# A change to a kernel

A Trainium2 kernel in raw Bass. Each change is traced through the code before it is run; then its result is given, and at the end why.

## The inputs

From the reference program:

~~~python
D_MODEL = 1024
BATCH = 1
SEQ = 1024
DEPTH = 1
GRID_W = 64
CTX_LEN = 256
CHUNK = 128
GMLP_HEADS = 4
GMLP_W = D_MODEL // 2
GMLP_DH = GMLP_W // GMLP_HEADS
MLSTM_HEADS = 4
MLSTM_W = D_MODEL // 2
MLSTM_DH = MLSTM_W // MLSTM_HEADS
D_MIX = GMLP_W + MLSTM_W
CONV_W = 3
N_EXPERTS = 16
EC_FACTOR = 2
D_EXPERT = 2 * D_MODEL
EPS = 1e-6
U_COL = 0
VG_COL = GMLP_W
Q_COL = 2 * GMLP_W
O_COL = Q_COL + MLSTM_W
K_COL = O_COL + MLSTM_W
PROJ_W = K_COL + 2 * MLSTM_W + 4 * MLSTM_HEADS
kernel_name = 'hybrid_gmlp_mlstm_expert_choice_dit_block'
_drawn_inputs = setup_inputs
def setup_inputs(seed: int = 0) -> dict:
    key = jax.random.key(seed)
    ks = jax.random.split(key, 22)
    nrm = lambda k, shape, s: jax.random.normal(k, shape, jnp.float32) * s
    f_bias = jnp.linspace(3.0, 6.0, MLSTM_HEADS, dtype=jnp.float32)
    return {
        'x': nrm(ks[0], (BATCH, SEQ, D_MODEL), 1.0),
        'c': nrm(ks[1], (BATCH, D_MODEL), 1.0),
        'ctx': nrm(ks[2], (BATCH, CTX_LEN, D_MODEL), 1.0),
        'c_ctx': nrm(ks[3], (D_MODEL,), 1.0),
        'w_mod': nrm(ks[4], (DEPTH, D_MODEL, 6 * D_MODEL), 0.5 * D_MODEL ** -0.5),
        'b_mod': nrm(ks[5], (DEPTH, 6 * D_MODEL), 0.02),
        'norm_mix_g': 1.0 + nrm(ks[6], (DEPTH, D_MODEL), 0.02),
        'w_in': nrm(ks[7], (DEPTH, D_MODEL, PROJ_W), D_MODEL ** -0.5),
        'conv_q': nrm(ks[8], (DEPTH, CONV_W, MLSTM_W), CONV_W ** -0.5),
        'conv_k': nrm(ks[9], (DEPTH, CONV_W, MLSTM_W), CONV_W ** -0.5),
        'b_igate': nrm(ks[10], (DEPTH, 2, MLSTM_HEADS), 0.1),
        'b_fgate': f_bias + nrm(ks[11], (DEPTH, 2, MLSTM_HEADS), 0.1),
        'gmlp_ws': nrm(ks[12], (DEPTH, GMLP_HEADS, CHUNK, CHUNK), CHUNK ** -0.5),
        'gmlp_bs': 1.0 + nrm(ks[13], (DEPTH, GMLP_HEADS, CHUNK), 0.02),
        'mlstm_norm_g': 1.0 + nrm(ks[14], (DEPTH, MLSTM_W), 0.02),
        'w_out': nrm(ks[15], (DEPTH, D_MIX, D_MODEL), D_MIX ** -0.5),
        'norm_ffn_g': 1.0 + nrm(ks[16], (DEPTH, D_MODEL), 0.02),
        'w_router': nrm(ks[17], (DEPTH, D_MODEL, N_EXPERTS), D_MODEL ** -0.5),
        'w_gate_e': nrm(ks[18], (DEPTH, N_EXPERTS, D_MODEL, D_EXPERT), D_MODEL ** -0.5),
        'w_up_e': nrm(ks[19], (DEPTH, N_EXPERTS, D_MODEL, D_EXPERT), D_MODEL ** -0.5),
        'w_down_e': nrm(ks[20], (DEPTH, N_EXPERTS, D_EXPERT, D_MODEL), D_EXPERT ** -0.5),
        'final_g': 1.0 + nrm(ks[21], (D_MODEL,), 0.02),
    }
def setup_inputs(seed=0):
    import zlib
    import numpy as np
    out = dict(_drawn_inputs(seed))
    spreads = {}
    factors = {'ctx': 16.374,
     'norm_mix_g': 7.75,
     'b_igate': 64.0,
     'gmlp_bs': 8.0,
     'mlstm_norm_g': 8.0,
     'norm_ffn_g': 8.0,
     'final_g': 7.372}
    for name, (base, spread) in spreads.items():
        noise = np.random.default_rng([zlib.crc32(name.encode()), seed]).standard_normal(out[name].shape)
        drawn = base * np.exp(spread * noise) if base else spread * noise
        out[name] = jnp.asarray(drawn.astype(out[name].dtype))
    for name, factor in factors.items():
        out[name] = (out[name] * factor).astype(out[name].dtype)
    return out
~~~

## The kernel

This version passes the check below. Parts that the changes do not touch are left out, as marked.

~~~python
import math
import concourse.bass as bass
from contextlib import ExitStack
from concourse import mybir
ALU = mybir.AluOpType
ACT = mybir.ActivationFunctionType
AX = mybir.AxisListType
F32 = mybir.dt.float32
F32R = mybir.dt.float32r
BF16 = mybir.dt.bfloat16
U32 = mybir.dt.uint32
P = 128
# ... lines 13 to 15 left out
def hybrid_block(nc, x, c, ctx, c_ctx, w_mod, b_mod, norm_mix_g, w_in, conv_q, conv_k, b_igate, b_fgate,
                 gmlp_ws, gmlp_bs, mlstm_norm_g, w_out, norm_ffn_g, w_router, w_gate_e, w_up_e,
                 w_down_e, final_g, out, ffn_in, stream, modrows):
    D = x.shape[2]
    T = x.shape[1]
    TC = ctx.shape[1]
    KT = D // P
    NT = T // P
    NTC = TC // P
    NE = w_router.shape[2]
    CAP = 2 * T // NE
    H = gmlp_ws.shape[1]
    W = H * P
    DE = w_gate_e.shape[3]
    ROWS = 32 + H
    TA = TC + T
    V1 = P + 1
# ... lines 33 to 35 left out
    xf = x[0]
# ... lines 37 to 39 left out
    wout = w_out[0].rearrange("(k p) n -> p k n", p=P)
# ... lines 41 to 46 left out
    HW = W // 2
    HP = [K0, K0 + HW, V0, V0 + HW, W, W + HW, 0, HW, Q0, Q0 + HW, O0, O0 + HW]
    HALF = 512
    NH2 = T // HALF
    GROUPS = [("g", h, 0, 0) for h in range(NH2)] + [("k", ct, h, 0) for ct in range(2) for h in range(NH2)]
# ... lines 52 to 62 left out
    HP_LAST = [max(n for n, g in enumerate(GROUPS) if g[3] == i) for i in range(len(HP))]
    def pbank(g):
        return g if g < WAVE else (g - WAVE) % 4
    MSLOT = 2
    ESLOT = 4
    GUC = DE // W
    DK = KT * W // D
# ... lines 70 to 74 left out
    with es:
        BASE = 16512
        KB = 1024
        SMALL, G2R, RA, HT, YG, KTR, VTR, QVR, YMR, TAIL, TOP = (
            0, 2816, 6912, 39680, 105216, 121600, 137984, 158624, 175008, 191392, 212856)
        HS, SR, KN, WK = HT, HT + 16 * KB, HT + 32 * KB, HT + 48 * KB
        def at(off, name, shape, dt=F32):
            return nc.alloc_sbuf_tensor_at(name, shape, dt, offset=BASE + off)
# ... lines 83 to 91 left out
        def sem(name):
            return es.enter_context(nc.semaphore(name))
        sm = region(SMALL, G2R)
        ident = sm("ident", [P, P])
# ... lines 96 to 100 left out
        stat = sm("stat", [P, 4, 16])
# ... lines 102 to 104 left out
        epsc = sm("epsc", [P, 1])
# ... lines 106 to 118 left out
        ring = at(RA, "ring", [P, MSLOT, KT, W])
        hTr = at(HT, "hTr", [P, KT, T])
        hTl = at(HT, "hTl", [P, KT, T], F32R)
        hTh = at(HT + 32 * KB, "hTh", [P, KT, T], F32R)
        hcr = at(YG, "hcr", [P, KT, TC])
        hcl = at(YG, "hcl", [P, KT, TC], F32R)
        hch = at(YG + 8 * KB, "hch", [P, KT, TC], F32R)
        moda = [at(o, f"moda{n}", [P, KT, W]) for n, o in enumerate((HT + 32 * KB, HT + 48 * KB, KTR, QVR))]
        wgr = at(VTR, "wgr", [P, KT, P])
        wgl = at(VTR, "wgl", [P, KT, P], F32R)
        wgh = at(VTR + 4 * KB, "wgh", [P, KT, P], F32R)
        mrow = at(VTR + 8 * KB, "mrow", [2, MOD_A, W])
        xs = at(YMR, "xs", [P, 4, D])
        ygT = at(YG, "ygT", [P, H, T])
        kT = at(KTR, "kT", [P, H, T])
        vt = at(VTR, "vt", [P, NTC + NT, H, V1])
# ... lines 135 to 140 stand in the diff
        gi = rq("gi", [ROWS, TA])
        gf = rq("gf", [ROWS, TA])
        rI = rq("rI", [R64, P])
        rF = rq("rF", [R64, P])
        rN = rq("rN", [R64, P])
        rB = rq("rB", [R64, P])
# ... lines 147 to 166 left out
        bns = tl("bns", [P, NT, H, 6])
        mv = tl("mv", [P, NT, H, 2])
        mvg = tl("mvg", [P, NT, 2])
        rsd = tl("rsd", [P, NT, H])
# ... lines 171 to 186 left out
        mpn = tl("mpn", [1, 2 * H, NT])
        decn = tl("decn", [1, 2 * H, NT])
        hs = at(HS, "hs", [P, NT, H, P])
        sS = at(SR, "sS", [P, NT, H, P])
        kn = at(KN, "kn", [P, NT, H, P])
        wk = region(WK, YG)
# ... lines 193 to 207 stand in the diff
        eaff = ot("eaff", [P, NT, NE])
        lgT = ot("lgT", [NE, NT, P])
        srt = ot("srt", [P, 2, NT])
        affT = ot("affT", [64, T // 2])
        topv = ot("topv", [64, CAP])
# ... lines 213 to 216 left out
        xe = at(HS, "xe", [P, D])
        xeh = at(HS + 4 * KB, "xeh", [P, KT, P], F32R)
        xel = at(HS + 8 * KB, "xel", [P, KT, P], F32R)
        yw = at(HS + 12 * KB, "yw", [P, D])
# ... lines 221 to 234 left out
        ps = es.enter_context(nc.psum_tensor("ps", [P, 8, 512], F32))
# ... lines 236 to 246 left out
        hp_in = [sem(f"hp_in{i}") for i in range(2)]
# ... lines 248 to 259 left out
        a2_ready = sem("a2_ready")
# ... lines 261 to 272 left out
        pj_done = sem("pj_done")
# ... lines 274 to 294 left out
        kt_t = sem("kt_t")
# ... lines 296 to 298 left out
        f_done = sem("f_done")
        qk_done = sem("qk_done")
        qs_done = sem("qs_done")
        st_done = sem("st_done")
# ... lines 303 to 305 left out
        h_done = sem("h_done")
        su_done = sem("su_done")
        state_up = sem("state_up")
        hstat_ready = sem("hstat_ready")
        hroot_ready = sem("hroot_ready")
        hscale_ready = sem("hscale_ready")
        hn_ready = sem("hn_ready")
        hn_t = sem("hn_t")
# ... lines 314 to 319 stand in the diff
        ss2_ready = sem("ss2_ready")
        h2_ready = sem("h2_ready")
        x2_out = [sem(f"x2_out{i}") for i in range(2)]
        h2_out = [sem(f"h2_out{i}") for i in range(2)]
        h2_t = sem("h2_t")
# ... lines 325 to 336 left out
        e_in = [sem(f"e_in{i}") for i in range(ESLOT)]
# ... lines 338 to 365 left out
            def link(ins):
                n[0] += 1
                ins.then_inc(s, 1)
                eng.wait_ge(s, n[0])
            return link
        def two(a, b):
            return ps[:, a:b, :].rearrange("p b n -> p (b n)")
# ... lines 373 to 379 left out
        VROW = {}
# ... lines 381 to 386 left out
        HEAD_PE = "t0 t1 t2 t3 r0 t4 t5 c0 r1 t6 t7 t8 t9 c1 r2".split()
        HEAD_DVE = "t0 t1 t2 t3 t4 t5 r0 t6 t7 c0 t8 r1 t9 c1".split()
        STEPS = [(j, d) for j in range(NT) for d in range(2)]
        NS = len(STEPS)
        NSU = NS - 2
        def chunk(s):
# ... lines 393 to 398 stand in the diff
        def ctx_col(d, n):
            a = 3 * R64 + n * ROWS + 32 * d
            return cols[:, a:a + H]
        def num_view(b):
            return ps[:, 4 + b, 0:2 * V1].rearrange("p (a v) -> p a v", v=V1)
        XS_TURNS = [len(range(i, NTC + NT, 4)) for i in range(4)]
        block = es.enter_context(nc.Block())
        @block.gpsimd
        def _(pool):
            link = chain(pool, pool_step)
            for t in range(4):
                src = cf[t * P:(t + 1) * P, :] if t < NTC else xf[(t - NTC) * P:(t - NTC + 1) * P, :]
                pool.dma_start(xs[:, t, :], src).then_inc(x_in[t], 16)
# ... lines 412 to 425 left out
            for n in range(4):
                src = w_in[0][:, G0 + H * n:G0 + H * (n + 1)].rearrange("(k p) n -> p k n", p=P)
                pool.dma_start(wgr[:, :, 32 * n:32 * n + H], src).then_inc(gates_in, 16)
                b = (b_igate, b_fgate)[n // 2][0, n % 2].rearrange("(h a) -> h a", a=1)
                pool.dma_start(gbias[32 * n:32 * n + H, :], b).then_inc(gates_in, 16)
            for t in range(4, NTC + NT):
                pool.wait_ge(xt_ready, t - 3)
                pool.dma_start(xs[:, t % 4, :], xf[(t - NTC) * P:(t - NTC + 1) * P, :]).then_inc(x_in[t % 4], 16)
# ... lines 434 to 442 left out
            pool.wait_ge(xt_ready, NTC + NT)
# ... lines 444 to 453 left out
            pool.wait_ge(pj_done, GAT["gc", 0, 0] + 1)
            pool.memset(vt[:, :, :, P:V1], 1.0).then_inc(consts_in, 1)
# ... lines 456 to 461 left out
            pool.dma_start(modrows.rearrange("a (i n) -> (a i) n", n=W), macc[0:MOD_B, 0, :]).then_inc(modrows_out, 16)
            pool.wait_ge(cols_ready, 1)
            pool.wait_ge(pj_free, GAT["v", NT - 1, 1] + 1)
            for s in range(NSU):
                d, c0 = STEPS[s][1], chunk(s)
                if s >= 2:
                    pool.wait_ge(su_done, s - 1)
                else:
# ... lines 470 to 485 stand in the diff
            for i in range(2):
                pool.wait_ge(h2_out[i], 16 * (NT // 2))
                pool.wait_ge(x2_out[i], 16 * (NT // 2))
            def gather(e):
                pool.sem_inc(pool_turn, 1)
# ... lines 491 to 493 left out
            def scatter(e):
                pool.wait_ge(yw_done, e + 1)
                pool.sem_inc(pool_turn, 1)
                pool.indirect_dma_start(
                    out=stream, out_offset=bass.IndirectOffsetOnAxis(ap=idx_e[:, 1:2], axis=0),
                    in_=yw[:, :], in_offset=None, compute_op=ALU.add).then_inc(added, 16)
# ... lines 500 to 522 left out
        def _(sp):
            def half_piece(i):
                if i >= 2:
                    sp.wait_ge(pj_done, HP_LAST[i - 2] + 1)
                sp.dma_start(hpr[i % 2][:], win[:, :, HP[i]:HP[i] + HW]).then_inc(hp_in[i % 2], 16)
            def mod_piece(n):
                a = MOD_ORDER[n] * W
                sp.dma_start(moda[n][:], wmod[:, :, a:a + W]).then_inc(mod_in[n], 16)
            sp.wait_ge(x_in[1], 16)
            mod_piece(0)
            sp.wait_ge(x_in[3], 16)
# ... lines 534 to 538 left out
            sp.wait_ge(pj_free, NH2)
            for n, t in enumerate((gi, gf)):
                for d in range(2):
                    r = n * 2 * H + d * H
                    sp.dma_start(ffn_in[r:r + H, :], t[32 * d:32 * d + H, TC:TA]).then_inc(gst_out, 16)
            sp.wait_ge(gst_out, 64)
            for n, t in enumerate((rI, rF)):
                src = ffn_in[n * 2 * H:(n + 1) * 2 * H, :].rearrange("r (c t) -> (r c) t", t=P)
# ... lines 547 to 555 stand in the diff
                if m < 2 * GUC:
                    w, c0 = (w_gate_e, w_up_e)[m % 2], m // 2 * W
                    src = w[0][e, :, c0:c0 + W].rearrange("(k p) n -> p k n", p=P)
                    dst = eslot(m % ESLOT)
                else:
                    r0 = (m - 2 * GUC) * DK * P
                    src = w_down_e[0][e, r0:r0 + DK * P, :].rearrange("(k p) n -> p k n", p=P)
# ... lines 563 to 572 stand in the diff
            with sp.Fori(1, NE) as e:
                for m in range(EC):
                    sp.wait_ge(lo_done, e * (2 * EC) + 2 * (m - ESLOT + 1))
                    load(e, m)
            sp.wait_ge(lo_done, 2 * EC * (NE - 1) + 2 * (EC - 2))
            sp.wait_ge(added, 16 * (NE - 1))
            for t in range(NT):
                sp.dma_start(finv[:, t, :], stream[t * P:(t + 1) * P, :]).then_inc(fin_in[t], 16)
            for t in range(NT):
                sp.wait_ge(fin_ready, t + 1)
                sp.dma_start(out[0][t * P:(t + 1) * P, :], finv[:, t, :]).then_inc(out_in, 16)
            sp.wait_ge(out_in, 16 * NT)
        @block.scalar
        def _(act):
# ... lines 587 to 599 left out
            def norm_copy(t):
# ... lines 601 to 603 left out
                act.activation(dst, two(b, b + 2).rearrange("p (k t) -> p k t", k=KT), ACT.Copy).then_inc(xt_free, 1)
            def piece_high(i):
                act.wait_ge(hp_in[i % 2], 16 * (i // 2 + 1))
                act.activation(hph[i % 2][:], hpr[i % 2][:], ACT.Copy).then_inc(hp_hi, 1)
            for t in range(NTC + NT):
# ... lines 609 to 612 left out
                act.activation(stat[:, 1, t:t + 1], stat[:, 0, t:t + 1], ACT.Sqrt, bias=epsc[:],
                               scale=1.0 / D).then_inc(ss_ready, 1)
# ... lines 615 to 632 left out
            def take_gates(g, a, n):
                act.wait_ge(pj_done, g + 1)
                act.activation(gi[:, a:a + n], ps[0:ROWS, pbank(g), 0:n], ACT.Identity, bias=gbias[0:ROWS, :])
                act.activation(gf[:, a:a + n], ps[64:64 + ROWS, pbank(g), 0:n], ACT.Identity,
                               bias=gbias[64:64 + ROWS, :]).then_inc(pj_free, 1)
# ... lines 638 to 716 left out
            for ct in range(H):
# ... lines 718 to 720 left out
                if ct == 0:
                    act.wait_ge(vgstat_ready, 1)
                    act.activation(rsd[:, :, 0], mvg[:, :, 1], ACT.Sqrt, bias=epsc[:]).then_inc(vgroot_ready, 1)
# ... lines 724 to 739 left out
            for ct in range(H):
                for h in range(NH2):
                    g = GAT["o", ct, h]
                    act.wait_ge(pj_done, g + 1)
                    half_o = ymT[:, ct, h * HALF:(h + 1) * HALF]
                    link(act.activation(half_o, ps[:, pbank(g), :], ACT.Sigmoid))
                    act.activation(half_o, half_o, ACT.Copy,
# ... lines 747 to 754 stand in the diff
                    if s >= 2:
                        act.wait_ge(num_done, s - 1)
                    ub = col("U", d, c0)
                    for h in range(H):
                        last = act.activation(et[:, s % 2, h], ps[:, 2, h * P:(h + 1) * P], ACT.Exp,
                                              bias=ub[:, h:h + 1])
                    last.then_inc(e_done, 1)
                    if s < NT:
                        act.wait_ge(qk_done, s + 1)
                        act.activation(sS[:, c0], ps[:, 1, :].rearrange("p (h t) -> p h t", h=H),
                                       ACT.Copy).then_inc(sk_c, 1)
                        act.wait_ge(kt_t, s + 1)
                        act.activation(kn[:, c0], ps[:, 0, :].rearrange("p (h d) -> p h d", h=H),
                                       ACT.Copy).then_inc(sk_c, 1)
                if 1 <= s <= NS:
                    act.wait_ge(num_done, s)
                    if s >= 3:
                        act.wait_ge(h_done, s - 2)
# ... lines 773 to 791 stand in the diff
                    act.wait_ge(rt_done, t - 1)
                act.activation(h2T[:, t % 2], two(4, 6).rearrange("p (k t) -> p k t", k=KT),
                               ACT.Copy).then_inc(h2_c, 1)
            def logit_copy(t):
                act.wait_ge(rt_done, t + 1)
# ... lines 797 to 808 stand in the diff
                    act.wait_ge(h2_ready, t)
                    act.dma_start(ffn_in[ORDER[t - 1] * P:(ORDER[t - 1] + 1) * P, :], h2[:, (t - 1) % 2, :]).then_inc(h2_out[(t - 1) % 2], 16)
# ... lines 811 to 816 stand in the diff
            feature_copy(NT - 1)
            logit_copy(NT - 1)
            act.wait_ge(ex_arg, 1)
            act.activation(eaff[:], eaff[:], ACT.Exp).then_inc(ex_done, 1)
            def features_high(e, r):
                act.wait_ge(xe_t, 2 * e + r + 1)
                hk = KT // 2
                act.activation(xeh[:, r * hk:(r + 1) * hk], ps[:, 7, :].rearrange("p (k t) -> p k t", k=hk),
                               ACT.Copy).then_inc(xeh_done, 1)
            def split_high(e, m, first):
                if m % 2 == 0:
                    pm = m // 2
                    act.wait_ge(e_in[pm % ESLOT], e * (16 * EC // ESLOT) + 16 * (pm // ESLOT + 1))
                if not first or m >= 4:
                    act.wait_ge(mm_done, e * (2 * EC) + m - 3)
                act.activation(whv[m % 4], eview(m), ACT.Copy).then_inc(hi_done, 1)
            def final_root(t):
# ... lines 834 to 837 left out
                act.activation(stat[:, 1, t:t + 1], stat[:, 0, t:t + 1], ACT.Sqrt, bias=epsc[:],
                               scale=1.0 / D).then_inc(froot_ready, 1)
            def expert(e, first, last):
                for m in range(2 * EC):
# ... lines 842 to 851 left out
                    if m % 4 == 1 and 9 <= m < 4 * GUC + 6:
                        q = (m - 9) // 4
                        act.wait_ge(hid_t, e * GUC + q + 1)
                        act.activation(hidh[:, 4 * q:4 * q + 4], ps[:, 4, :].rearrange("p (k t) -> p k t", k=4),
                                       ACT.Copy).then_inc(hidh_done, 1)
# ... lines 857 to 869 left out
            for n in range(2):
                act.wait_ge(tok_sum, n + 1)
                act.activation(xe[:, n * W:(n + 1) * W], tok[:, n * W:(n + 1) * W], ACT.Square,
                               accum_out=lastst[:, 0, n:n + 1]).then_inc(tok_sq, 1)
            act.wait_ge(tok_sq, 3)
            act.activation(lastst[:, 2, 0:1], lastst[:, 1, 0:1], ACT.Sqrt, bias=epsc[:],
                           scale=1.0 / D).then_inc(tok_root, 1)
        @block.tensor
        def _(pe):
            def mm(o, l, r, start, stop):
                return pe.matmul(o, l, r, start=start, stop=stop)
            def mm3(o, lh, ll, rh, rl, start, stop):
                mm(o, ll, rh, start, False)
                mm(o, lh, rl, False, False)
                return mm(o, lh, rh, False, stop)
# ... lines 885 to 1042 left out
            def front(s):
                d, c0 = STEPS[s][1], chunk(s)
# ... lines 1045 to 1049 left out
                if s >= 1:
                    pe.wait_ge(qs_done, s)
                mm(ps[:, 3, :], sel[:, NT * d + c0], bdf[:].rearrange("p h t -> p (h t)"), True, True).then_inc(f_done, 1)
                if s < NT:
# ... lines 1054 to 1062 left out
                    last.then_inc(kt_t, 1)
            def back(s):
                d, c0 = STEPS[s][1], chunk(s)
                pe.wait_ge(st_done, s + 1)
                pe.wait_ge(qs_done, s + 1)
                if s >= 2:
                    pe.wait_ge(state_up, s - 1)
                if s >= 1:
                    pe.wait_ge(h_done, s)
                for h in range(H):
                    o = ps[:, 4 + h // 2, h % 2 * V1:(h % 2 + 1) * V1]
                    mm(o, et[:, s % 2, h], vt[:, NTC + c0, h], True, False)
                    last = mm(o, qs[:, s % 2, h], state[:, d, h], False, True)
                last.then_inc(num_done, 1)
                if s >= NSU:
                    return
                pe.wait_ge(sk_c, min(2 * s + 2, 2 * NT))
                pe.wait_ge(vw_done, s + 1)
                if s >= 1:
                    pe.wait_ge(state_up, s)
                for h in range(H):
                    last = mm(ps[:, 6 + h // 2, h % 2 * V1:(h % 2 + 1) * V1], kn[:, c0, h], vw[:, s % 2, h], True, True)
                last.then_inc(su_done, 1)
            pe.wait_ge(k_ready, 2 * H)
            pe.wait_ge(q_ready, H)
            pe.wait_ge(cst_ready, 2)
            pe.wait_ge(sel_ready, 1)
# ... lines 1090 to 1131 stand in the diff
                last.then_inc(h2_t, 1)
            def route(t):
# ... lines 1134 to 1151 stand in the diff
            last.then_inc(lg_t, 1)
            pe.wait_ge(aff_ready, 1)
            for n in range(NT // 2):
                last = pe.transpose(ps[0:64, 0, n * P:(n + 1) * P], aff[:, n].rearrange("p a e -> p (a e)"), ident[:])
            last.then_inc(aff_t, 1)
            pe.wait_ge(top_ready, 1)
            for i in range(2):
                last = pe.transpose(ps[:, 2, 64 * i:64 * (i + 1)], topf[:, i], ident[0:64, 0:64])
# ... lines 1160 to 1215 left out
        def _(dve):
# ... lines 1217 to 1227 left out
            def mod_bias(n):
                nc4 = W // P
                a = MOD_ORDER[n] * nc4
                bias = vcol[:, VROW["b_mod"] + a:VROW["b_mod"] + a + nc4].unsqueeze(2).to_broadcast([P, nc4, 2])
# ... lines 1232 to 1462 left out
            for n in range(NT):
# ... lines 1464 to 1466 left out
                yv = ygT[:, :, n * P:(n + 1) * P]
# ... lines 1468 to 1470 left out
            for ct in range(H):
                dve.wait_ge(pj_free, GAT["q", ct, NH2 - 1] + 1)
                conv(qT[:, ct], raw, T, VROW["conv_q"], ct).then_inc(conv_done, 1)
# ... lines 1474 to 1484 left out
            def close_step(s):
                d, c0 = STEPS[s][1], chunk(s)
# ... lines 1487 to 1491 left out
                if j < NT // 2:
# ... lines 1493 to 1495 left out
                    last.then_inc(h_done, 1)
                else:
                    for h in range(H):
                        last = dve.scalar_tensor_tensor(out=hs[:, c0, h], in0=num_view(h // 2)[:, h % 2, 0:P],
                                                        scalar=dn[:, 2, h:h + 1], in1=hs[:, c0, h],
                                                        op0=ALU.mult, op1=ALU.add)
                    link(last)
                    dve.nop().then_inc(h_done, 1)
                if s < NSU:
                    dve.wait_ge(su_done, s + 1)
                    a = 32 * d + c0
                    for h in range(H):
                        upd = ps[:, 6 + h // 2, h % 2 * V1:(h % 2 + 1) * V1]
                        last = dve.scalar_tensor_tensor(out=state[:, d, h], in0=state[:, d, h],
# ... lines 1510 to 1523 stand in the diff
                    if s >= 2:
                        dve.wait_ge(num_done, s - 1)
                    dve.tensor_tensor(qs[:, s % 2], qT[:, :, c0 * P:(c0 + 1) * P],
                                      ps[:, 3, :].rearrange("p (h t) -> p h t", h=H), ALU.mult).then_inc(qs_done, 1)
                    dve.wait_ge(sk_c, min(2 * s + 1, 2 * NT))
                    dve.wait_ge(e_done, s + 1)
                    dve.tensor_tensor(et[:, s % 2], et[:, s % 2], sS[:, c0], ALU.mult).then_inc(st_done, 1)
                if 1 <= s <= NS:
# ... lines 1532 to 1572 stand in the diff
            link(dve.memset(aff[:], 0.0))
            link(dve.tensor_reduce(srt[:, 0, :], lg, AX.X, ALU.max))
            dve.tensor_tensor(eaff[:], lg, srt[:, 0, :].unsqueeze(2).to_broadcast([P, NT, NE]),
                              ALU.subtract).then_inc(ex_arg, 1)
            dve.wait_ge(ex_done, 1)
            link(dve.tensor_reduce(srt[:, 1, :], eaff[:], AX.X, ALU.add))
            link(dve.reciprocal(srt[:, 1, :], srt[:, 1, :]))
            for q in range(2):
                n = slice(q * NT // 2, (q + 1) * NT // 2)
                last = dve.tensor_tensor(aff[:, :, q, 0:NE], eaff[:, n],
                                         srt[:, 1, n].unsqueeze(2).to_broadcast([P, NT // 2, NE]), ALU.mult)
# ... lines 1584 to 1699 left out
def kernel(**inputs):
# ... lines 1701 to 1711 left out
    ffn_in = nc.dram_tensor("ffn_in", shape[1:], F32, kind="Internal").ap()
    stream = nc.dram_tensor("stream", shape[1:], F32, kind="Internal").ap()
    modrows = nc.dram_tensor("modrows", (1, 4 * shape[2]), F32, kind="Internal").ap()
# ... lines 1715 to 1717 left out
~~~

## The check

Each version is built for the chip and then run in the instruction-level simulator with its race detector on. The run must end, and the outputs must be finite and agree with the reference within bounds. A version can fail by a data race, a semaphore race, a deadlock, NaN or inf, wrong values, a read of memory that it has not written, or a refusal by the build. The simulator fills memory that was never written with NaN and refuses most reads of bytes that still belong to an earlier tile.

## Change 1, to the kernel above

~~~diff
--- before.py
+++ after.py
@@ -135,6 +135,13 @@
         qT = at(QVR, "qT", [P, H, T])
         vg = at(QVR, "vg", [P, NT, W])
         ymT = at(YMR, "ymT", [P, H, T])
+        ygTl = at(YG, "ygTl", [P, H, T], F32R)
+        ygTh = at(RA + 16 * KB, "ygTh", [P, H, T], F32R)
+        ymTl = at(YMR, "ymTl", [P, H, T], F32R)
+        ymTh = [at(VTR + ((NTC + n) * H * V1 * 4 + 31) // 32 * 32, f"ymTh{n}", [P, H, P], F32R) for n in range(NT)]
+        wor = [at(o, f"wor{n}", [P, KT, W]) for n, o in enumerate((RA, KTR))]
+        wol = [at(o, f"wol{n}", [P, KT, W], F32R) for n, o in enumerate((RA, KTR))]
+        woh = [at(o, f"woh{n}", [P, KT, W], F32R) for n, o in enumerate((KN, SR))]
         mbw = at(YMR, "mbw", [P, 3, 2, W])
         macc = at(YMR + 12 * KB, "macc", [P, 2, W])
         rq = region(QVR, YMR)
@@ -193,15 +200,14 @@
         et = wk("et", [P, 2, H, P])
         qs = wk("qs", [P, 2, H, P])
         vw = wk("vw", [P, 2, H, V1])
-        xr = at(HS, "xr", [P, 2, D])
-        x2 = at(HS + 8 * KB, "x2", [P, 2, D])
+        x2 = [at(o, f"x2_{i}", [P, D]) for i, o in enumerate((QVR + 12 * KB, VTR))]
         h2 = at(WK, "h2", [P, 2, D])
         h2T = at(WK + 8 * KB, "h2T", [P, 2, KT, P])
         oq = region(QVR, YMR)
         grow = oq("grow", [P, D])
         a2row = oq("a2row", [P, D])
         b2row = oq("b2row", [P, D])
-        sq = oq("sq", [P, D])
+        ffng = at(WK + 12 * KB, "ffng", [P, D])
         ot = region(TAIL, TOP)
         wr = ot("wr", [P, KT, NE])
         aff = ot("aff", [P, NT // 2, 2, 32])
@@ -314,6 +320,12 @@
         ym_ready = sem("ym_ready")
         op_in = sem("op_in")
         xr_in = [sem(f"xr_in{i}") for i in range(2)]
+        wo_hi = sem("wo_hi")
+        wo_lo = sem("wo_lo")
+        yg_hi = sem("yg_hi")
+        yg_lo = sem("yg_lo")
+        ym_hi = sem("ym_hi")
+        ym_lo = sem("ym_lo")
         op_done = sem("op_done")
         op_free = sem("op_free")
         x2_ready = sem("x2_ready")
@@ -393,6 +405,13 @@
             j, d = STEPS[s]
             return j if d == 0 else NT - 1 - j
         ORDER = [chunk(s) for s in range(NT, NS)]
+        WO_TURN = [(0, 0), (0, 2), (1, 0), (1, 2), (0, 4), (0, 6), (1, 4), (1, 6)]
+        ROOTS = [[slice(2, 6)], [slice(0, 2), slice(6, 8)]]
+        assert sorted(ORDER[0:4]) == [2, 3, 4, 5]
+        def obank(t):
+            return 6 if t == 0 else 2 * (t % 2)
+        def hbank(n):
+            return 4 + n % 2 if n < 4 else 6
         def col(kind, d, c0):
             a = "UWE".index(kind) * R64 + 32 * d + c0
             return cols[:, a:a + 8 * (H - 1) + 1:8]
@@ -470,16 +489,19 @@
                     pool.wait_ge(pj_done, len(GROUPS))
                 w = col("W", d, c0).unsqueeze(2).to_broadcast([P, H, V1])
                 pool.tensor_tensor(vw[:, s % 2], vt[:, NTC + c0], w, ALU.mult).then_inc(vw_done, 1)
-            pool.wait_ge(ym_ready, NT)
+            pool.wait_ge(su_done, NSU)
+            pool.wait_ge(f_done, NS)
+            pool.wait_ge(qs_done, NS)
             pool.dma_start(wr[:], w_router[0].rearrange("(k p) n -> p k n", p=P)).then_inc(op_in, 16)
             for dst, src, s in ((grow, modrows[:, 0:D], op_in), (b2row, modrows[:, D:2 * D], op_in),
-                                (a2row, modrows[:, 2 * D:3 * D], op_in), (sq, norm_ffn_g, op_in),
+                                (a2row, modrows[:, 2 * D:3 * D], op_in), (ffng, norm_ffn_g, op_in),
                                 (g2row, modrows[:, 3 * D:4 * D], g2_in)):
                 pool.dma_start(dst[:], src[0].partition_broadcast(P)).then_inc(s, 16)
             for t in range(NT):
                 if t >= 2:
-                    pool.wait_ge(x2_ready, t - 1)
-                pool.dma_start(xr[:, t % 2, :], xf[ORDER[t] * P:(ORDER[t] + 1) * P, :]).then_inc(xr_in[t % 2], 16)
+                    pool.wait_ge(x2_out[t % 2], 16 * (t // 2))
+                    pool.wait_ge(h2_ready, t - 1)
+                pool.dma_start(x2[t % 2][:], xf[ORDER[t] * P:(ORDER[t] + 1) * P, :]).then_inc(xr_in[t % 2], 16)
             pool.wait_ge(g2_in, 16)
             pool.wait_ge(idx_ready, 1)
             pool.dma_start(fgrow[:], final_g.partition_broadcast(P)).then_inc(fg_in, 16)
@@ -547,9 +569,10 @@
                 sp.dma_start(t[:], src).then_inc(gl_in, 16)
             for i in range(2, len(HP)):
                 half_piece(i)
-            for i in range(2):
-                sp.wait_ge(pj_done, HP_LAST[len(HP) - 2 + i] + 1)
-                sp.dma_start(ring[:, i], wout[:, :, i * W:(i + 1) * W]).then_inc(hp_in[i], 16)
+            sp.wait_ge(pj_done, HP_LAST[len(HP) - 2] + 1)
+            sp.dma_start(wor[0][:], wout[:, :, 0:W]).then_inc(hp_in[0], 16)
+            sp.wait_ge(kt_t, NT)
+            sp.dma_start(wor[1][:], wout[:, :, W:2 * W]).then_inc(hp_in[1], 16)
             def eslot(m):
                 return ring[:, m] if m < MSLOT else ring2[:, m - MSLOT]
             def load(e, m):
@@ -563,10 +586,8 @@
                     dst = eslot(m % ESLOT).rearrange("p k n -> p (k n)").rearrange("p (k n) -> p k n", k=DK)
                 sp.dma_start(dst, src).then_inc(e_in[m % ESLOT], 16)
             for m in range(EC):
-                if m < MSLOT:
+                if m < ESLOT:
                     sp.wait_ge(op_done, NT)
-                elif m < ESLOT:
-                    sp.wait_ge(ym_ready, NT)
                 else:
                     sp.wait_ge(lo_done, 2 * (m - ESLOT + 1))
                 load(0, m)
@@ -747,8 +768,27 @@
                                    scale=vcol[:, VROW["mlstm_g"] + ct:VROW["mlstm_g"] + ct + 1]).then_inc(pj_free, 1)
                 if ct == 0:
                     piece_high(11)
+            def out_high(i):
+                n, k = WO_TURN[i]
+                if i in (0, 2):
+                    act.wait_ge(hp_in[n], 16 * (len(HP) // 2 + 1))
+                act.activation(woh[n][:, k:k + 2], wor[n][:, k:k + 2], ACT.Copy).then_inc(wo_hi, 1)
+            def head_roots(i):
+                act.wait_ge(hstat_ready, i + 1)
+                for c1 in ROOTS[i]:
+                    last = act.activation(rsd[:, c1], mv[:, c1, :, 1], ACT.Sqrt, bias=epsc[:])
+                last.then_inc(hroot_ready, 1)
+            def head_scale(n):
+                act.wait_ge(hscale_ready, n // 4 + 1)
+                for h in range(H):
+                    last = act.activation(hs[:, ORDER[n], h], hs[:, ORDER[n], h], ACT.Identity,
+                                          scale=rsd[:, ORDER[n], h:h + 1], bias=mv[:, ORDER[n], h, 0:1])
+                last.then_inc(hn_ready, 1)
+            def gated_high(n):
+                act.wait_ge(ym_ready, n + 1)
+                act.activation(ymTh[ORDER[n]][:], ymT[:, :, ORDER[n] * P:(ORDER[n] + 1) * P], ACT.Copy).then_inc(ym_hi, 1)
             act.wait_ge(cols_ready, 1)
-            for s in range(NS + 4):
+            for s in range(NS + 1):
                 if s < NS:
                     d, c0 = STEPS[s][1], chunk(s)
                     act.wait_ge(m_done, s + 1)
@@ -773,19 +813,27 @@
                     act.activation(den[:, (s - 1) % 2, 0, :].rearrange("p (a b) -> p a b", a=2),
                                    ps[:, 4:6, 0:2 * V1].rearrange("p a (b v) -> p a b v", v=V1)[:, :, :, P],
                                    ACT.Abs).then_inc(abs_done, 1)
-                if NT <= s - 3 < NS:
-                    n = s - 3 - NT
-                    c1 = chunk(s - 3)
-                    act.wait_ge(hscale_ready, n + 1)
-                    for h in range(H):
-                        last = act.activation(hs[:, c1, h], hs[:, c1, h], ACT.Identity, scale=rsd[:, c1, h:h + 1],
-                                              bias=mv[:, c1, h, 0:1])
-                    last.then_inc(hn_ready, 1)
-                if NT <= s - 2 < NS:
-                    n = s - 2 - NT
-                    c1 = chunk(s - 2)
-                    act.wait_ge(hstat_ready, n + 1)
-                    act.activation(rsd[:, c1], mv[:, c1, :, 1], ACT.Sqrt, bias=epsc[:]).then_inc(hroot_ready, 1)
+                if 1 <= s <= H:
+                    act.activation(ygTh[:, s - 1], ygT[:, s - 1], ACT.Copy).then_inc(yg_hi, 1)
+                if s == NS - 1:
+                    act.wait_ge(su_done, NSU)
+                    out_high(0)
+                    out_high(1)
+            act.wait_ge(st_done, NS)
+            for i in range(2, 6):
+                out_high(i)
+            head_roots(0)
+            out_high(6)
+            head_scale(0)
+            head_scale(1)
+            out_high(7)
+            head_scale(2)
+            gated_high(0)
+            gated_high(1)
+            head_scale(3)
+            gated_high(2)
+            head_roots(1)
+            head_scale(4)
             def feature_copy(t):
                 act.wait_ge(h2_t, t + 1)
                 if t >= 2:
@@ -797,12 +845,10 @@
                 act.activation(lgT[:, ORDER[t], :], ps[0:NE, 7, 0:P], ACT.Copy).then_inc(lg_c, 1)
             for t in range(NT):
                 act.wait_ge(x2_ready, t + 1)
-                act.dma_start(stream[ORDER[t] * P:(ORDER[t] + 1) * P, :], x2[:, t % 2, :]).then_inc(x2_out[t % 2], 16)
+                act.dma_start(stream[ORDER[t] * P:(ORDER[t] + 1) * P, :], x2[t % 2][:]).then_inc(x2_out[t % 2], 16)
                 if t >= 1:
                     act.wait_ge(ss2_ready, t)
-                else:
-                    act.wait_ge(a2_ready, 1)
-                link(act.activation(sq[:], x2[:, t % 2, :], ACT.Square, accum_out=stat[:, 0, t:t + 1]))
+                link(act.activation(h2[:, t % 2], x2[t % 2][:], ACT.Square, accum_out=stat[:, 0, t:t + 1]))
                 act.activation(stat[:, 1, t:t + 1], stat[:, 0, t:t + 1], ACT.Sqrt, bias=epsc[:],
                                scale=1.0 / D).then_inc(ss2_ready, 1)
                 if t >= 1:
@@ -811,6 +857,10 @@
                     feature_copy(t - 1)
                 if t >= 2:
                     logit_copy(t - 2)
+                if t + 5 < NT:
+                    head_scale(t + 5)
+                if t + 3 < NT:
+                    gated_high(t + 3)
             act.wait_ge(h2_ready, NT)
             act.dma_start(ffn_in[ORDER[NT - 1] * P:(ORDER[NT - 1] + 1) * P, :], h2[:, (NT - 1) % 2, :]).then_inc(h2_out[(NT - 1) % 2], 16)
             logit_copy(NT - 2)
@@ -1090,42 +1140,71 @@
             pe.wait_ge(consts_in, 3)
             pe.wait_ge(pj_free, len(GROUPS))
             front(0)
-            for s in range(NS + 3):
+            for s in range(NS):
                 if s + 1 < NS:
                     front(s + 1)
-                if s < NS:
-                    back(s)
-                if NT <= s - 3:
-                    n = s - 3 - NT
-                    pe.wait_ge(hn_ready, n + 1)
-                    if n >= 1:
-                        pe.wait_ge(ym_ready, n)
-                    for h in range(H):
-                        last = pe.transpose(ps[:, 0, h * P:(h + 1) * P], hs[:, chunk(s - 3), h], ident[:])
-                    last.then_inc(hn_t, 1)
-            def y_tile(k, t):
-                src = ygT if k < H else ymT
-                return src[:, k % H, t * P:(t + 1) * P]
-            pe.wait_ge(hp_in[0], 16 * (len(HP) // 2 + 1))
-            pe.wait_ge(hp_in[1], 16 * (len(HP) // 2 + 1))
+                back(s)
+            def head_turn(n):
+                pe.wait_ge(hn_ready, n + 1)
+                if n >= 2:
+                    pe.wait_ge(ym_ready, min(n, 4) - 1 if n < 5 else n)
+                if n == 4:
+                    pe.wait_ge(op_free, 1)
+                for h in range(H):
+                    last = pe.transpose(ps[:, hbank(n), h * P:(h + 1) * P], hs[:, ORDER[n], h], ident[:])
+                last.then_inc(hn_t, 1)
+            def out_product(t, n, k):
+                a, b = ORDER[t] * P, (ORDER[t] + 1) * P
+                if k < H:
+                    yh, yl = ygTh[:, k, a:b], ygTl[:, k, a:b]
+                else:
+                    yh, yl = ymTh[ORDER[t]][:, k - H], ymTl[:, k - H, a:b]
+                return mm3(ps[:, obank(t) + n, :], yh, yl, woh[n][:, k], wol[n][:, k], k == 0, k == KT - 1)
+            def weights_low(n, k):
+                pe.wait_ge(wo_lo, WO_TURN.index((n, k // 2 * 2)) + 1)
+            def out_first(n, ks):
+                for k in ks:
+                    weights_low(n, k)
+                    for t in range(3):
+                        out_product(t, n, k)
+            def out_rest(t):
+                pe.wait_ge(ym_lo, t + 1)
+                for n in range(2):
+                    for k in range(H, KT):
+                        if t == 0:
+                            weights_low(n, k)
+                        last = out_product(t, n, k)
+                last.then_inc(op_done, 1)
             def out_projection(t):
-                pe.wait_ge(ym_ready, t + 1)
-                if t < 2:
-                    pe.wait_ge(h_done, NS)
-                    pe.wait_ge(state_up, NSU)
-                    if t == 1:
-                        pe.wait_ge(ym_ready, NT)
-                else:
-                    pe.wait_ge(op_free, t - 1)
+                pe.wait_ge(ym_lo, t + 1)
+                pe.wait_ge(op_free, t - 1)
                 for n in range(2):
                     for k in range(KT):
-                        last = mm(ps[:, 2 - 2 * (t % 2) + n, :], y_tile(k, ORDER[t]), ring[:, n, k, :],
-                                  k == 0, k == KT - 1)
+                        last = out_product(t, n, k)
                 last.then_inc(op_done, 1)
+            pe.wait_ge(yg_lo, H)
+            pe.wait_ge(state_up, NSU)
+            pe.wait_ge(st_done, NS)
+            pe.wait_ge(qs_done, NS)
+            out_first(0, range(H))
+            pe.wait_ge(h_done, NS)
+            out_first(1, range(2))
+            head_turn(0)
+            head_turn(1)
+            out_first(1, range(2, H))
+            head_turn(2)
+            out_rest(0)
+            head_turn(3)
+            out_rest(1)
+            head_turn(4)
+            out_rest(2)
+            head_turn(5)
             def to_features(t):
                 pe.wait_ge(h2_ready, t + 1)
                 if t >= 1:
                     pe.wait_ge(h2_c, t)
+                else:
+                    pe.wait_ge(ym_ready, 4)
                 for k in range(KT):
                     last = pe.transpose(ps[:, 4 + k // 4, k % 4 * P:(k % 4 + 1) * P],
                                         h2[:, t % 2, k * P:(k + 1) * P], ident[:])
@@ -1134,18 +1213,18 @@
                 pe.wait_ge(h2_c, t + 1)
                 if t == 0:
                     pe.wait_ge(op_in, 16 * 5)
-                    pe.wait_ge(ym_ready, NT)
                 if t >= 1:
                     pe.wait_ge(lg_c, t)
                 for k in range(KT):
                     last = mm(ps[0:NE, 7, 0:P], wr[:, k, :], h2T[:, t % 2, k], k == 0, k == KT - 1)
                 last.then_inc(rt_done, 1)
-            for t in range(NT + 2):
-                if t < NT:
+            for t in range(2, NT + 2):
+                if 3 <= t < NT:
                     out_projection(t)
-                if t >= 2:
-                    to_features(t - 2)
-                    route(t - 2)
+                    if t + 3 < NT:
+                        head_turn(t + 3)
+                to_features(t - 2)
+                route(t - 2)
             pe.wait_ge(lg_c, NT)
             for n in range(NT):
                 last = pe.transpose(ps[:, 6, n * NE:(n + 1) * NE], lgT[:, n, :], ident[0:NE, 0:NE])
@@ -1510,14 +1589,40 @@
                                                         scalar=decb[:, a + 8 * h:a + 8 * h + 1], in1=upd,
                                                         op0=ALU.mult, op1=ALU.add)
                     last.then_inc(state_up, 1)
-                if j >= NT // 2:
-                    for h in range(H):
-                        last = dve.bn_stats(bns[:, c0, h, :], hs[:, c0, h])
-                    link(last)
-                    for h in range(H):
-                        last = dve.bn_aggr(mv[:, c0, h, :], bns[:, c0, h, :])
+            def head_stats(n):
+                c1 = ORDER[n]
+                for h in range(H):
+                    last = dve.bn_stats(bns[:, c1, h, :], hs[:, c1, h])
+                link(last)
+                for h in range(H):
+                    last = dve.bn_aggr(mv[:, c1, h, :], bns[:, c1, h, :])
+                if n % 4 == 3:
                     last.then_inc(hstat_ready, 1)
-            for s in range(NS + 4):
+            def head_factors(i):
+                dve.wait_ge(hroot_ready, i + 1)
+                for c1 in ROOTS[i]:
+                    last = dve.reciprocal(rsd[:, c1], rsd[:, c1])
+                link(last)
+                for c1 in ROOTS[i]:
+                    last = dve.scalar_tensor_tensor(out=mv[:, c1, :, 0], in0=mv[:, c1, :, 0], scalar=-1.0,
+                                                    in1=rsd[:, c1], op0=ALU.mult, op1=ALU.mult)
+                last.then_inc(hscale_ready, 1)
+            def head_gate(n):
+                yv = ymT[:, :, ORDER[n] * P:(ORDER[n] + 1) * P]
+                dve.wait_ge(hn_t, n + 1)
+                dve.tensor_tensor(yv, yv, ps[:, hbank(n), :].rearrange("p (h t) -> p h t", h=H),
+                                  ALU.mult).then_inc(ym_ready, 1)
+            def gated_low(n):
+                a, b = ORDER[n] * P, (ORDER[n] + 1) * P
+                dve.wait_ge(ym_hi, n + 1)
+                dve.tensor_tensor(ymTl[:, :, a:b], ymT[:, :, a:b], ymTh[ORDER[n]][:].bitcast(F32),
+                                  ALU.subtract).then_inc(ym_lo, 1)
+            def out_low(i):
+                n, k = WO_TURN[i]
+                dve.wait_ge(wo_hi, i + 1)
+                dve.tensor_tensor(wol[n][:, k:k + 2], wor[n][:, k:k + 2], woh[n][:, k:k + 2].bitcast(F32),
+                                  ALU.subtract).then_inc(wo_lo, 1)
+            for s in range(NS + 1):
                 if s < NS:
                     d, c0 = STEPS[s][1], chunk(s)
                     dve.wait_ge(f_done, s + 1)
@@ -1532,41 +1637,55 @@
                     if s >= 3:
                         dve.wait_ge(state_up, min(s - 2, NSU))
                     close_step(s - 1)
-                if NT <= s - 2 < NS:
-                    n, c1 = s - 2 - NT, chunk(s - 2)
-                    dve.wait_ge(hroot_ready, n + 1)
-                    link(dve.reciprocal(rsd[:, c1], rsd[:, c1]))
-                    dve.scalar_tensor_tensor(out=mv[:, c1, :, 0], in0=mv[:, c1, :, 0], scalar=-1.0, in1=rsd[:, c1],
-                                             op0=ALU.mult, op1=ALU.mult).then_inc(hscale_ready, 1)
-                if NT <= s - 4 < NS:
-                    n, c1 = s - 4 - NT, chunk(s - 4)
-                    dve.wait_ge(hn_t, n + 1)
-                    yv = ymT[:, :, c1 * P:(c1 + 1) * P]
-                    dve.tensor_tensor(yv, yv, ps[:, 0, :].rearrange("p (h t) -> p h t", h=H),
-                                      ALU.mult).then_inc(ym_ready, 1)
+                if 2 <= s <= H + 1:
+                    k = s - 2
+                    dve.wait_ge(yg_hi, k + 1)
+                    dve.tensor_tensor(ygTl[:, k], ygT[:, k], ygTh[:, k].bitcast(F32), ALU.subtract).then_inc(yg_lo, 1)
+                if s >= NS - 1:
+                    out_low(s - NS + 1)
+            head_stats(0)
+            out_low(2)
+            for n in range(1, 4):
+                head_stats(n)
+            out_low(3)
+            head_factors(0)
+            out_low(4)
+            out_low(5)
+            head_gate(0)
+            head_gate(1)
+            gated_low(0)
+            gated_low(1)
+            out_low(6)
+            out_low(7)
+            head_gate(2)
+            gated_low(2)
+            for n in range(4, NT):
+                head_stats(n)
             def normed(t):
                 dve.wait_ge(ss2_ready, t + 1)
                 link(dve.reciprocal(stat[:, 2, t:t + 1], stat[:, 1, t:t + 1]))
-                if t >= 2:
-                    dve.wait_ge(h2_out[t % 2], 16 * (t // 2))
-                    dve.wait_ge(h2_t, t - 1)
-                link(dve.scalar_tensor_tensor(out=h2[:, t % 2], in0=x2[:, t % 2], scalar=stat[:, 2, t:t + 1],
+                link(dve.scalar_tensor_tensor(out=h2[:, t % 2], in0=x2[t % 2][:], scalar=stat[:, 2, t:t + 1],
                                               in1=a2row[:], op0=ALU.mult, op1=ALU.mult))
                 dve.tensor_tensor(h2[:, t % 2], h2[:, t % 2], b2row[:], ALU.add).then_inc(h2_ready, 1)
+            head_factors(1)
             dve.wait_ge(op_in, 16 * 5)
-            dve.scalar_tensor_tensor(out=a2row[:], in0=a2row[:], scalar=1.0, in1=sq[:], op0=ALU.add,
+            dve.scalar_tensor_tensor(out=a2row[:], in0=a2row[:], scalar=1.0, in1=ffng[:], op0=ALU.add,
                                      op1=ALU.mult).then_inc(a2_ready, 1)
             dve.wait_ge(a2_ready, 1)
             for t in range(NT):
                 dve.wait_ge(op_done, t + 1)
                 if t >= 2:
-                    dve.wait_ge(x2_out[t % 2], 16 * (t // 2))
-                dve.tensor_tensor(x2[:, t % 2], two(2 - 2 * (t % 2), 4 - 2 * (t % 2)), grow[:], ALU.mult).then_inc(op_free, 1)
+                    dve.wait_ge(h2_out[t % 2], 16 * (t // 2))
+                    dve.wait_ge(h2_t, t - 1)
+                dve.tensor_tensor(h2[:, t % 2], two(obank(t), obank(t) + 2), grow[:], ALU.mult).then_inc(op_free, 1)
                 dve.wait_ge(xr_in[t % 2], 16 * (t // 2 + 1))
                 dve.wait_ge(op_free, t + 1)
-                dve.tensor_tensor(x2[:, t % 2], x2[:, t % 2], xr[:, t % 2], ALU.add).then_inc(x2_ready, 1)
+                dve.tensor_tensor(x2[t % 2][:], x2[t % 2][:], h2[:, t % 2], ALU.add).then_inc(x2_ready, 1)
                 if t >= 1:
                     normed(t - 1)
+                if t + 3 < NT:
+                    head_gate(t + 3)
+                    gated_low(t + 3)
             normed(NT - 1)
             dve.wait_ge(lg_t, 1)
             lg = ps[:, 6, 0:NT * NE].rearrange("p (n e) -> p n e", n=NT)
~~~

### Trace

1. Hunks in order.
- Tensors: `ygTl` over `ygT`, `ygTh` at RA+16K, `ymTl` over `ymT`, `ymTh[n]` inside `vt`'s slots, `wor/wol` at RA and KTR, `woh` at KN and SR.
- `xr` and `sq` go. `x2` splits to QVR+12K and VTR. `ffng` sits at WK+12K.
- Six new semaphores, plus `WO_TURN`, `ROOTS`, `obank` and `hbank`.
- Pool: new waits before the row loads, and x goes straight into `x2`.
- SP: weight loads to RA and KTR, and all four expert slots wait for `op_done`.
- ACT, PE, DVE: head normalisation moves behind the scan, and the out projection becomes a three-product split.

2. Constants. NT=8, NS=16, NSU=14, H=4. Steps 8 to 15 give ORDER = [4,3,5,2,6,1,7,0], so the assert holds. `ROOTS[0]` covers chunks 2..5, the first four.

3. Does `ymTh[n]` fit? A `vt` slot is 4·129·4 = 2064 bytes. n=0: 2·2064 = 4128, aligned. n=1: 6192 rounds to 6208 and ends at 8256, which is 4·2064. n=7: 18592+2048 = 20640, the end of VTR. `x2[1]` takes VTR+0..4096, below 4128. Disjoint.

4. WK. `et` covers 0..4096, `qs` 4096..8192, `vw` 8192..12320. `ffng` starts at 12288 and shares 32 bytes with `vw`, whose last PE read precedes `pool.wait_ge(su_done, NSU)`. `h2T[:,1]` also covers `ffng`. Its first write is `feature_copy(1)`, after h2_t 2, hence after h2_ready 2, which follows `dve.wait_ge(a2_ready, 1)`. Safe.

5. `woh[0]` over `kn`: ACT waits su_done 14 at s=15, and the last `kn` read is in back(13). `woh[1]` over `sS`: `act.wait_ge(st_done, NS)` stands before out_high(2), the first with n=1. `wor[1]` over `kT`: SP waits kt_t 8. The qk lines of `front` are partly left out, but they belong to s<NT, and PE matmuls complete in program order.

6. `ygTh` goes over ring slot 1. ACT writes it at s=1..4, after `num_done` 1, and PE starts the scan only after `pj_free, len(GROUPS)`. DVE writes `ygTl[:, k]` at s=k+2 after yg_hi k+1. PE reads after yg_lo 4.

7. Weight counts. hp_in[0] receives six half pieces plus one, 112, which is 16·(6+1). The same holds for hp_in[1]. `weights_low`: (0,0)→1, (0,2)→2, (1,0)→3, (1,2)→4, (0,4)→5, (0,6)→6, (1,4)→7, (1,6)→8. DVE issues out_low(0) at s=15, out_low(1) at s=16, then 2..7 in order.

8. PSUM entry. out_first(0) writes banks 6, 2, 0. Bank 6: state_up 14. Bank 2: st_done 16 follows e_done 16. Bank 0: DVE passed sk_c 16. out_first(1) writes 7, 3, 1: bank 3 is released by qs_done 16, bank 1 by sk_c 16. Head turns 0 and 1 write banks 4 and 5 after h_done 16, and the ACT `Abs` read feeds the factors used before h_done. Does interleaving open groups clear partial sums? The Trainium skill's PSUM page says the first matmul's flag clears a whole bank on the written quadrants. Each open group here has a bank to itself, so none is cut.

9. PSUM reuse. head_turn(2) waits ym_ready 1 and head_turn(3) waits 2, the earlier gates of banks 4 and 5. head_turn(4) moves to bank 6 after op_free 1. Turns 5, 6, 7 wait ym_ready 5, 6, 7. to_features(0) waits ym_ready 4 before banks 4 and 5. out_projection(3) in banks 2,3 waits op_free 2; t=4 in banks 0,1 waits 3.

10. Deadlock before the projection loop? ACT out_high 2..5, then head_roots(0) needs hstat 1. DVE needs wo_hi 3 for out_low(2), present. head_scale(0) needs hscale 1, after out_low(3), present. DVE head_gate(0) needs hn_t 1; PE needs wo_lo 3 and hn_ready 1, both issued. gated_low(0) needs ym_hi 1, which ACT issues after head_scale(2). head_gate(2) needs head_turn(2), with wo_lo 4 and hn_ready 3. gated_low(2) precedes head_stats(4..7), and ACT's gated_high(2) precedes head_roots(1). It moves.

11. Loop turns. DVE t=0: op_done 1, x2_ready 1, head_gate(3) with hn_t 4 from PE after out_rest(0). ACT t=0: head_scale(5), gated_high(3). DVE t=1: normed(0), head_gate(4). PE head_turn(5) then meets ym_ready 5. DVE t=2: h2_out[0]≥16 and h2_t≥1, given by ACT t=1 and to_features(0). PE t=3: head_turn(6) needs ym_ready 6 from DVE t=2 and hn_ready 7 from ACT t=1, before to_features(1) and ACT's feature_copy(1). PE t=4: head_turn(7) needs ym_ready 7 from DVE t=3, whose h2_t 2 exists. Later turns have no head work except ACT's and DVE's t=4 gate. No cycle.

12. `h2` as scratch. DVE writes the gated product and adds it into `x2`; ACT waits x2_ready and squares into `h2`; `normed` overwrites after ss2_ready. Reuse at t≥2 waits h2_out and h2_t. `x2` reload waits x2_out and h2_ready t-1, which covers DMA out, the square and the norm's read.

13. DVE dependences. The Trainium skill's Vector page warns that a same-engine read after write is not made safe by the drain. `bn_stats`→`bn_aggr` and reciprocal→`scalar_tensor_tensor` go through `link`; op_free t+1 stands between the `h2` write and its read; gated_low waits ym_hi.

14. Earlier overwrites. `wr` in TAIL now lands after f_done, su_done and qs_done, and `lgT[:,4]` is written in ACT t=2 before head_scale(7) reads `mv` and `rsd`. `wr`..`lgT` spans roughly the first 6 KB of TAIL. The `tl` order before `bns` is left out, so an overlap cannot be shown.

15. Expert slots 2 and 3 wait only `op_done, NT`, while `x2[1]` of t=7 at VTR is still live. Whether `ring2` reaches VTR depends on a line that is left out. With SR and KN as its home the `op_done` wait covers `woh`. Open, not a finding.

16. Weighed: every printed count, bank and handoff closes. The riskiest new access is `x2[1]` at VTR, closed against `ymTh[0]` by the 4128 offset but open against `ring2`; a race there or on TAIL is the remaining risk. The forecast is a pass.

Verdict before the run: it passes the check (chance of passing: 66 in 100).

### Result

The version passed the check. It also gave the right result on a Trainium2 chip.

## Why change 1 passed

A near version deadlocked:

~~~text
DeadlockException: Deadlock detected!
simulate(): machine quiescent with 10 timeline(s) still parked — deadlock:
  Core 0: DVE waits for PL, PL waits for DVE.
  The program has branches, so an instruction said to be still to come may never run.
  Core 0: DVE is stuck at I-7103 (TensorScalarPtr, kernel.py:1675): op_in (Sem186) is 0 and must be >= 80. PL I-368 (DMACopy, kernel.py:494) would add 16, but PL is stuck at it; 4 more instructions would add to it.
[cut]
~~~

From that version to this one (the hunks that bear on the fault; one other is left out):

~~~diff
--- before.py
+++ after.py
@@ -201,6 +201,5 @@
         qs = wk("qs", [P, 2, H, P])
         vw = wk("vw", [P, 2, H, V1])
-        xr = at(HS, "xr", [P, 2, D])
-        x2 = at(HS + 8 * KB, "x2", [P, 2, D])
+        x2 = [at(o, f"x2_{i}", [P, D]) for i, o in enumerate((QVR + 12 * KB, VTR))]
         h2 = at(WK, "h2", [P, 2, D])
         h2T = at(WK + 8 * KB, "h2T", [P, 2, KT, P])
@@ -209,5 +208,5 @@
         a2row = oq("a2row", [P, D])
         b2row = oq("b2row", [P, D])
-        sq = oq("sq", [P, D])
+        ffng = at(WK + 12 * KB, "ffng", [P, D])
         ot = region(TAIL, TOP)
         wr = ot("wr", [P, KT, NE])
@@ -491,14 +490,17 @@
                 w = col("W", d, c0).unsqueeze(2).to_broadcast([P, H, V1])
                 pool.tensor_tensor(vw[:, s % 2], vt[:, NTC + c0], w, ALU.mult).then_inc(vw_done, 1)
-            pool.wait_ge(ym_ready, NT)
+            pool.wait_ge(su_done, NSU)
+            pool.wait_ge(f_done, NS)
+            pool.wait_ge(qs_done, NS)
             pool.dma_start(wr[:], w_router[0].rearrange("(k p) n -> p k n", p=P)).then_inc(op_in, 16)
             for dst, src, s in ((grow, modrows[:, 0:D], op_in), (b2row, modrows[:, D:2 * D], op_in),
-                                (a2row, modrows[:, 2 * D:3 * D], op_in), (sq, norm_ffn_g, op_in),
+                                (a2row, modrows[:, 2 * D:3 * D], op_in), (ffng, norm_ffn_g, op_in),
                                 (g2row, modrows[:, 3 * D:4 * D], g2_in)):
                 pool.dma_start(dst[:], src[0].partition_broadcast(P)).then_inc(s, 16)
             for t in range(NT):
                 if t >= 2:
-                    pool.wait_ge(x2_ready, t - 1)
-                pool.dma_start(xr[:, t % 2, :], xf[ORDER[t] * P:(ORDER[t] + 1) * P, :]).then_inc(xr_in[t % 2], 16)
+                    pool.wait_ge(x2_out[t % 2], 16 * (t // 2))
+                    pool.wait_ge(h2_ready, t - 1)
+                pool.dma_start(x2[t % 2][:], xf[ORDER[t] * P:(ORDER[t] + 1) * P, :]).then_inc(xr_in[t % 2], 16)
             pool.wait_ge(g2_in, 16)
             pool.wait_ge(idx_ready, 1)
@@ -1214,5 +1214,4 @@
                 if t == 0:
                     pe.wait_ge(op_in, 16 * 5)
-                    pe.wait_ge(ym_ready, NT)
                 if t >= 1:
                     pe.wait_ge(lg_c, t)
@@ -1666,12 +1665,10 @@
                 dve.wait_ge(ss2_ready, t + 1)
                 link(dve.reciprocal(stat[:, 2, t:t + 1], stat[:, 1, t:t + 1]))
-                if t >= 2:
-                    dve.wait_ge(h2_out[t % 2], 16 * (t // 2))
-                    dve.wait_ge(h2_t, t - 1)
-                link(dve.scalar_tensor_tensor(out=h2[:, t % 2], in0=x2[:, t % 2], scalar=stat[:, 2, t:t + 1],
+                link(dve.scalar_tensor_tensor(out=h2[:, t % 2], in0=x2[t % 2][:], scalar=stat[:, 2, t:t + 1],
                                               in1=a2row[:], op0=ALU.mult, op1=ALU.mult))
                 dve.tensor_tensor(h2[:, t % 2], h2[:, t % 2], b2row[:], ALU.add).then_inc(h2_ready, 1)
+            head_factors(1)
             dve.wait_ge(op_in, 16 * 5)
-            dve.scalar_tensor_tensor(out=a2row[:], in0=a2row[:], scalar=1.0, in1=sq[:], op0=ALU.add,
+            dve.scalar_tensor_tensor(out=a2row[:], in0=a2row[:], scalar=1.0, in1=ffng[:], op0=ALU.add,
                                      op1=ALU.mult).then_inc(a2_ready, 1)
             dve.wait_ge(a2_ready, 1)
@@ -1679,13 +1676,12 @@
                 dve.wait_ge(op_done, t + 1)
                 if t >= 2:
-                    dve.wait_ge(x2_out[t % 2], 16 * (t // 2))
-                dve.tensor_tensor(x2[:, t % 2], two(obank(t), obank(t) + 2), grow[:], ALU.mult).then_inc(op_free, 1)
+                    dve.wait_ge(h2_out[t % 2], 16 * (t // 2))
+                    dve.wait_ge(h2_t, t - 1)
+                dve.tensor_tensor(h2[:, t % 2], two(obank(t), obank(t) + 2), grow[:], ALU.mult).then_inc(op_free, 1)
                 dve.wait_ge(xr_in[t % 2], 16 * (t // 2 + 1))
                 dve.wait_ge(op_free, t + 1)
-                dve.tensor_tensor(x2[:, t % 2], x2[:, t % 2], xr[:, t % 2], ALU.add).then_inc(x2_ready, 1)
+                dve.tensor_tensor(x2[t % 2][:], x2[t % 2][:], h2[:, t % 2], ALU.add).then_inc(x2_ready, 1)
                 if t >= 1:
                     normed(t - 1)
-                if t == 0:
-                    head_factors(1)
                 if t + 3 < NT:
                     head_gate(t + 3)
~~~

The easiest place to break is the row-vector handshake. DVE stands at `dve.wait_ge(op_in, 16 * 5)` before its projection loop. By then it has run only `head_gate(0)` to `head_gate(2)`, so `ym_ready` is 3; gates 3 to 7 run inside the loop.

The near version's Pool queue held `pool.wait_ge(ym_ready, NT)`, that is 8, before the five loads that raise `op_in` to 80. The message shows this cycle: DVE stuck with `op_in` 0, PL stuck at a DMACopy that would add 16, four more behind it. The rule comes from code and message: a wait may not need increments queued behind a wait that it feeds.

Here Pool waits `su_done` NSU, `f_done` NS and `qs_done` NS instead. All come from scan work that precedes DVE's `op_in` wait.

The old wait also guarded memory: `xr` and `x2` together filled the 16 KB of `hs`, which later `head_scale` and transposes still read. Moving `x2` to QVR+12 KB and VTR makes the earlier waits enough. x now loads straight into `x2`, guarded by `x2_out` and `h2_ready`.

A second cycle also went: `route(0)` waited `ym_ready` NT, while `head_turn(6)` and `head_turn(7)` come later on PE (its effect alone: not run).

The trace in hindsight. The forecast was right. Steps 10 and 11 decided it, and their head and gate counts recount correctly. They declare "No cycle" without tracing `op_in` 80 against Pool's new waits, the one handshake that the near run shows broken. Step 14 names those waits only for overwriting, and no step notes the removal of `ym_ready` NT from `route(0)`. Step 12 does close the `x2` reload.

Step 5 rested partly on left-out qk lines, step 14 on the unseen `tl` order, and step 15 on the unseen home of `ring2` and a guess at SR and KN. The pass settles the TAIL and `ring2` doubts for the simulator; the chip run gave the right result.

To carry over. When work that raises a semaphore moves into a later loop, list every queue that waits for its final count, and check that none of them must first supply something the loop waits for. If such a wait is weakened, check which buffers it also protected.
